# A change to a kernel

A Trainium2 kernel in Tile. Each change is traced through the code before it is run; then its result is given, and at the end why.

## The inputs

From the reference program:

~~~python
D_MODEL = 1024
BATCH = 1
SEQ = 256
DEPTH = 2
EPS = 1e-6
HEAD_DIM = 64
ATTN_Q_HEADS = 8
ATTN_KV_HEADS = 2
ATTN_GROUP = ATTN_Q_HEADS // ATTN_KV_HEADS
ATTN_WIDTH = ATTN_Q_HEADS * HEAD_DIM
KV_WIDTH = ATTN_KV_HEADS * HEAD_DIM
WINDOW = 128
ATTN_BLOCK = WINDOW
ROPE_THETA = 10000.0
SSM_HEADS = 8
SSM_HEAD_DIM = 64
SSM_WIDTH = SSM_HEADS * SSM_HEAD_DIM
SSM_GROUPS = 2
SSM_HEADS_PER_GROUP = SSM_HEADS // SSM_GROUPS
SSM_STATE = 128
CONV_WIDTH = 4
CONV_CH = SSM_WIDTH + 2 * SSM_GROUPS * SSM_STATE
CHUNK = 128
MIX_WIDTH = ATTN_WIDTH + SSM_WIDTH
IN_WIDTH = ATTN_WIDTH + 2 * KV_WIDTH + SSM_WIDTH + CONV_CH + SSM_HEADS
IN_SPLITS = [ATTN_WIDTH,
             ATTN_WIDTH + KV_WIDTH,
             ATTN_WIDTH + 2 * KV_WIDTH,
             ATTN_WIDTH + 2 * KV_WIDTH + SSM_WIDTH,
             ATTN_WIDTH + 2 * KV_WIDTH + SSM_WIDTH + CONV_CH]
FFN_DIM = 2816
N_EXPERTS = 8
TOP_K = 2
EXPERT_DIM = 3584
MOE_BLOCK = 256
N_DENSE = (DEPTH + 1) // 2
~~~

The reference program's inputs, by name, type and shape:

~~~text
x: float32 [1, 256, 1024]
c: float32 [1, 1024]
positions: int32 [1, 256]
ada_w: float32 [2, 1024, 6144]
ada_b: float32 [2, 6144]
norm_mix_g: float32 [2, 1024]
norm_ffn_g: float32 [2, 1024]
w_in: float32 [2, 1024, 2312]
w_out: float32 [2, 1024, 1024]
attn_sinks: float32 [2, 8]
conv_w: float32 [2, 4, 1024]
conv_b: float32 [2, 1024]
dt_bias: float32 [2, 8]
a_log: float32 [2, 8]
d_skip: float32 [2, 8]
ssm_norm_g: float32 [2, 512]
ffn_w_gate: float32 [1, 1024, 2816]
ffn_w_up: float32 [1, 1024, 2816]
ffn_w_down: float32 [1, 2816, 1024]
router_w: float32 [1, 1024, 8]
moe_w_gate: float32 [1, 8, 1024, 3584]
moe_w_up: float32 [1, 8, 1024, 3584]
moe_w_down: float32 [1, 8, 3584, 1024]
final_norm_g: float32 [1024]
~~~

## The kernel

This version passes the check below. Parts that the changes do not touch are left out, as marked.

~~~python
import numpy as np
from contextlib import ExitStack
import concourse.bass as bass
import concourse.tile as tile
from concourse import mybir
F32 = mybir.dt.float32
F32R = mybir.dt.float32r
I32 = mybir.dt.int32
U32 = mybir.dt.uint32
AF = mybir.ActivationFunctionType
OP = mybir.AluOpType
AX = mybir.AxisListType
P = 128
D = 1024
KT = D // P
T = 256
# ... lines 17 to 20 left out
NE = 8
# ... lines 22 to 24 left out
RAW = 2080
# ... lines 26 to 29 left out
def two_pi_parts():
    left = 2.0 * np.pi
    parts = []
# ... lines 33 to 40 left out
class Weight:
    def __init__(self, parts, nk, width):
        self.parts, self.half, self.width = parts, nk // 2, width
# ... lines 44 to 47 left out
    def hi(self, k, a=0, b=None):
        return self._at(0, k)[:, a:b]
    def lo(self, k, a=0, b=None):
        return self._at(1, k)[:, a:b]
class Stream:
    def __init__(self, nc, raw_pool, split_pool, units):
        self.nc, self.raw_pool, self.split_pool, self.units = nc, raw_pool, split_pool, units
        self.loaded = 0
        self.consumed = 0
        self.done = [False] * len(units)
        self.tiles = {}
        self.parts = {}
        self.next = 0
        self.split_to = 0
        self.split_unit = None
        self.split_half = 0
        self.split_count = 0
        self.used_count = 0
    def pump(self):
        while self.consumed < len(self.units) and self.done[self.consumed]:
            self.consumed += 1
        while self.loaded < len(self.units) and self.loaded < self.consumed + RAW_BUFS:
            u = self.units[self.loaded]
            t = self.raw_pool.tile([P, RAW], F32, name="raw")
            for a, b, src in u["loads"]:
                n = len(src.shape) - 1
                dst = t[:, a:b]
                if n == 2:
                    dst = dst.rearrange("p (k f) -> p k f", k=src.shape[1])
# ... lines 77 to 79 left out
    def _split(self):
# ... lines 81 to 92 left out
        hi = self.split_pool.tile([P, RAW // 2], F32R, name="hi")
        lo = self.split_pool.tile([P, RAW // 2], F32R, name="lo")
# ... lines 95 to 111 left out
        while j not in self.parts or len(self.parts[j]) < 2:
# ... lines 113 to 126 left out
def trunk(ctx, tc, x, c, positions, ada_w, ada_b, norm_mix_g, norm_ffn_g, w_in, w_out, attn_sinks,
# ... lines 128 to 130 left out
    V, A, G, PE = nc.vector, nc.scalar, nc.gpsimd, nc.tensor
    const = ctx.enter_context(tc.tile_pool(name="const", bufs=1))
    raw_pool = ctx.enter_context(tc.tile_pool(name="raws", bufs=RAW_BUFS))
    split_pool = ctx.enter_context(tc.tile_pool(name="splits", bufs=SPLIT_BUFS))
    act = ctx.enter_context(tc.tile_pool(name="act", bufs=1))
    psum = ctx.enter_context(tc.tile_pool(name="psum", bufs=1, space=bass.MemoryType.PSUM))
    def ps(tag):
        return psum.tile([P, 512], F32, name="ps_" + tag, tag=tag, bufs={"w": 3, "m": 3, "d": 1, "a": 1}[tag])
    def bcast_rows(src, n, off=0):
# ... lines 140 to 142 left out
        units.append(dict(kind="w", tag=tag, loads=loads, n=n))
    def add_cols(tag, w2d, c0, width):
        for kh in range(2):
            src = w2d[kh * 512:(kh + 1) * 512, c0:c0 + width].rearrange("(k p) f -> p k f", p=P)
            add_w(tag, [(0, 4 * width, src)], 4 * width)
    def add_rows(tag, w2d, r0, nrow):
        src = w2d[r0:r0 + nrow * P, :].rearrange("(k p) f -> p k f", p=P)
        add_w(tag, [(0, nrow * D, src)], nrow * D)
    def add_ada(l, g, k):
        units.append(dict(kind="raw", tag=("ada", l, g, k), n=2048,
                          loads=[(0, 2048, ada_w[l, k * P:(k + 1) * P, g * 2048:(g + 1) * 2048])]))
    WIN = [("bc", 1792, 520), ("x", 1280, 512), ("q", 0, 512), ("kv", 512, 256), ("z0", 768, 256), ("z1", 1024, 256)]
    def win_units(l):
        out_ = []
        for tag, c0, width in WIN:
            if width == 256:
                src = w_in[l, :, c0:c0 + width].rearrange("(k p) f -> p k f", p=P)
                out_.append(lambda s=src, t=tag: add_w((t, l), [(0, 8 * 256, s)], 8 * 256))
            else:
                for kh in range(2):
                    src = w_in[l, kh * 512:(kh + 1) * 512, c0:c0 + width].rearrange("(k p) f -> p k f", p=P)
                    out_.append(lambda s=src, t=tag, w=width: add_w((t, l), [(0, 4 * w, s)], 4 * w))
        return out_
    FCH = [(i * 512, min(512, FFN - i * 512)) for i in range((FFN + 511) // 512)]
    def ffn_units():
        out_ = []
        for ci, (c0, w) in enumerate(FCH):
            for half in range(0, w, 256):
                for wt, tag in ((ffn_w_gate[0], "g"), (ffn_w_up[0], "u")):
                    src = wt[:, c0 + half:c0 + half + 256].rearrange("(k p) f -> p k f", p=P)
                    out_.append(lambda s=src, t=tag: add_w((t, "ffn"), [(0, 2048, s)], 2048))
                src = ffn_w_down[0, c0 + half:c0 + half + 256, :].rearrange("(k p) f -> p k f", p=P)
                out_.append(lambda s=src: add_w(("d", "ffn"), [(0, 2048, s)], 2048))
        return out_
    def add_ada_half(l, part, k2):
        src = ada_w[l, k2 * 2 * P:(k2 + 1) * 2 * P, 4096 + part * D:4096 + (part + 1) * D].rearrange("(k p) f -> p k f", p=P)
        units.append(dict(kind="raw", tag=("adah", l, part, k2), n=2048, loads=[(0, 2048, src)]))
# ... lines 180 to 183 left out
    for k in range(KT):
# ... lines 185 to 187 left out
    for k in range(KT):
        add_ada(0, 1, k)
    for k2 in range(4):
        add_ada_half(0, 0, k2)
    wo_units(0)
    for k2 in range(4):
        add_ada_half(0, 1, k2)
    n_ffn = 3 * FFN // 256
    n_late = 3 * KT
    ada_at = [(i + 1) * n_late // n_ffn - i * n_late // n_ffn for i in range(n_ffn)]
    n = 0
    for i, f in enumerate(ffn_units()):
        f()
        for _ in range(ada_at[i]):
            add_ada(1, n // KT, n % KT)
            n += 1
    for f in win_units(1):
        f()
    wo_units(1)
    def add_down(e, ch):
        for hf in range(2):
# ... lines 209 to 214 stand in the diff
            if pend_d is not None:
                add_down(*pend_d)
            pend_d = (e, ch)
    add_down(*pend_d)
    S = Stream(nc, raw_pool, split_pool, units)
    xtok = act.tile([P, 2, D], F32, name="xtok", tag="A8")
    for b in range(2):
        nc.sync.dma_start(xtok[:, b, :], x[0, b * P:(b + 1) * P, :])
    rows1 = act.tile([P, P], F32, name="rows1", tag="sq", bufs=3)
    rows2 = act.tile([P, P], F32, name="rows2", tag="sq", bufs=3)
    o = 0
    col = {}
    for nm, t, n in (("nmg", norm_mix_g, 16), ("nfg", norm_ffn_g, 16), ("ng", ssm_norm_g, 8),
                     ("cb", conv_b, 16), ("cw", conv_w, 64), ("fg", final_norm_g, 8)):
        src = bass.AP(tensor=t.tensor, offset=t.offset, ap=[[P, n], [1, P]])
        nc.scalar.dma_start(rows1[o:o + n, :], src)
# ... lines 231 to 235 left out
    small = const.tile([P, 4, DEPTH * 8], F32)
# ... lines 237 to 239 left out
    pos_i = const.tile([P, 2], I32)
    nc.scalar.dma_start(pos_i, bass.AP(tensor=positions.tensor, offset=positions.offset, ap=[[1, P], [P, 2]]))
    ifr = const.tile([P, 32], F32)
    nc.scalar.dma_start(ifr, bcast_rows(inv_freq, 32))
    rw = const.tile([P, KT, NE], F32)
    nc.scalar.dma_start(rw, router_w[0].rearrange("(k p) e -> p k e", p=P))
    jp = const.tile([P, P], F32)
    G.iota(jp, pattern=[[1, P]], base=0, channel_multiplier=-1, allow_small_or_imprecise_dtypes=True)
    iota_t = const.tile([P, T], F32)
    G.iota(iota_t, pattern=[[1, T]], base=0, channel_multiplier=0, allow_small_or_imprecise_dtypes=True)
    ident = const.tile([P, P], F32)
    V.tensor_scalar(ident, jp, 0.0, None, op0=OP.is_equal)
    tri = const.tile([P, P], F32)
    V.tensor_scalar(tri, jp, 0.0, None, op0=OP.is_ge)
    before = const.tile([P, P], F32)
    V.tensor_scalar(before, jp, 0.0, None, op0=OP.is_gt)
    BF = mybir.dt.bfloat16
    amask2 = const.tile([P, 2, T], BF)
    amask4 = const.tile([P, 4, P], BF)
    dmask4 = const.tile([P, 4, P], BF)
    identb = const.tile([P, P], BF)
# ... lines 261 to 267 left out
    ones = const.tile([P, P], F32)
    V.memset(ones, 1.0)
    sel4 = const.tile([P, 1], F32)
    V.memset(sel4, 1.0 / 32.0)
    tok1 = const.tile([P, 2], F32)
    G.iota(tok1, pattern=[[P, 2]], base=1, channel_multiplier=1, allow_small_or_imprecise_dtypes=True)
    vt = const.tile([P, P], F32)
    p = ps("w")
    PE.transpose(p[:, 0:P], rows1, ident)
    PE.transpose(p[:, P:P + 104], rows2[0:104, :], ident[0:104, 0:104])
    V.tensor_copy(vt, p[:, 0:P])
    adab = const.tile([P, 96], F32)
    V.tensor_copy(adab, p[:, P + 8:P + 104])
    aneg = const.tile([P, DEPTH * 8], F32)
    A.activation(aneg, alog_bc, AF.Exp)
    V.tensor_scalar(aneg, aneg, -1.0, None, op0=OP.mult)
    ct = const.tile([P, KT], F32)
    A.activation(ct, p[:, P:P + 8], AF.Silu)
    xT = const.tile([P, KT, T], F32)
    for b in range(2):
        for h in range(2):
            p = ps("w")
            for k in range(4):
                PE.transpose(p[:, k * P:(k + 1) * P], xtok[:, b, (4 * h + k) * P:(4 * h + k + 1) * P], ident)
            V.tensor_copy(xT[:, 4 * h:4 * h + 4, b * P:(b + 1) * P], p.rearrange("p (k t) -> p k t", k=4))
    cs2 = const.tile([P, 2, 2, 64], F32)
    posf = const.tile([P, 2], F32)
# ... lines 295 to 299 left out
    for w_ in range(2):
# ... lines 301 to 303 left out
        V.tensor_scalar(kk, ang, 1.0 / (2.0 * np.pi), quarter, op0=OP.mult, op1=OP.add)
        V.tensor_scalar(kk, kk, MAGIC, -MAGIC, op0=OP.add, op1=OP.add)
        r = act.tile([P, 2, 32], F32, name="rr", tag="t1c")
        V.scalar_tensor_tensor(r, kk, -tp[0], ang, op0=OP.mult, op1=OP.add)
        for part in tp[1:]:
            V.scalar_tensor_tensor(r, kk, -part, r, op0=OP.mult, op1=OP.add)
        lim = 3.1415925
        V.tensor_scalar(r, r, quarter * 2.0 * np.pi, lim, op0=OP.add, op1=OP.min)
        V.tensor_scalar(r, r, -lim, None, op0=OP.max)
        if w_ == 0:
            A.activation(cs2[:, 0, :, 0:32], r, AF.Sin)
            V.tensor_copy(cs2[:, 0, :, 32:64], cs2[:, 0, :, 0:32])
# ... lines 316 to 325 stand in the diff
        j, t = S.take_raw(("ada", l, g, k))
        if k == 0:
            ada_ps[0] = ps("a")
        p = ada_ps[0]
        for i in range(4):
            PE.matmul(p[32 * i:32 * i + 32, :], ct[:, k:k + 1].to_broadcast([P, 32]), t[:, i * 512:(i + 1) * 512],
                      start=(k == 0), stop=(k == KT - 1))
        S.release(j)
        if k == KT - 1:
            ada_out(l, g, p)
    ada_acc = {}
    def ada_late(l, g, k):
        j, t = S.take_raw(("ada", l, g, k))
        if k == 0:
            ada_acc[g] = act.tile([P, 2048], F32, name="adacc", tag=("A8", "B8", "xbc")[g])
# ... lines 341 to 344 left out
        if k == KT - 1:
# ... lines 346 to 349 left out
    def ada_out(l, g, p):
        r = act.tile([P, 512], F32, name="adar", tag="adar")
        A.activation(r, p, AF.Copy)
        p2 = ps("a")
        for i in range(4):
            PE.transpose(p2[:, i * P:(i + 1) * P], r[:, i * P:(i + 1) * P], ident)
# ... lines 356 to 358 left out
    def ada_half(l, part, k2):
        j, t = S.take_raw(("adah", l, part, k2))
        if k2 == 0:
            ada_ps[0] = ps("a")
        p = ada_ps[0]
        for k in range(2):
            kk = k2 * 2 + k
            for i in range(2):
                q = k * 2 + i
                PE.matmul(p[32 * q:32 * q + 32, :], ct[:, kk:kk + 1].to_broadcast([P, 32]),
                          t[:, k * D + i * 512:k * D + (i + 1) * 512], start=(k2 == 0), stop=(k2 == 3))
        S.release(j)
        if k2 == 3:
# ... lines 372 to 378 left out
            dst = modT[l][:, o0:o0 + 8].rearrange("p (c j) -> p c j", c=2)
            V.tensor_tensor(dst, pv[:, 0:2, :], adab[:, l * 48 + o0:l * 48 + o0 + 8].rearrange("p (c j) -> p c j", c=2), op=OP.add)
            V.tensor_tensor(dst, pv[:, 2:4, :], dst, op=OP.add)
    def mod(l, i):
        return modT[l][:, i * 8:(i + 1) * 8]
# ... lines 384 to 399 left out
    class Norm:
        def __init__(self):
            self.p = None
        def add(self, k):
            if self.p is None:
                self.p = ps("m")
            sq = act.tile([P, T], F32, name="sq", tag="sq", bufs=3)
            A.activation(sq, xT[:, k, :], AF.Square)
            i = k % 4
            PE.matmul(self.p[32 * i:32 * i + 32, 0:T], ones[:, 0:32], sq, start=(k < 4), stop=(k >= 4))
        def rstd(self):
            part = act.tile([P, T], F32, name="npart", tag="kT")
            A.activation(part, self.p[:, 0:T], AF.Copy)
            p2 = ps("m")
            for b in range(2):
                PE.matmul(p2[:, b:b + 1], part[:, b * P:(b + 1) * P], sel4, start=True, stop=True)
            return rsqrt(p2[:, 0:2], 1.0 / D, 2, "n")
        def rstd_bc(self):
            y = self.rstd()
            p3 = ps("m")
            for b in range(2):
                PE.matmul(p3[:, b * P:(b + 1) * P], y[:, b:b + 1].to_broadcast([P, P]), ident, start=True, stop=True)
            return p3[:, 0:T]
    def make_amp(l, which):
        amp = act.tile([P, KT], F32, name="amp", tag="amp", bufs=2)
# ... lines 425 to 431 stand in the diff
        sh = mod(l, 3 * which)
        for k in range(KT):
# ... lines 434 to 441 stand in the diff
        PE.matmul(o_, s_hi, m_hi, start=start, stop=False, skip_group_check=True)
        PE.matmul(o_, s_hi, m_lo, start=False, stop=False, skip_group_check=True)
        PE.matmul(o_, s_lo, m_hi, start=False, stop=stop, skip_group_check=True)
    chains = []
    def spawn(gen):
        chains.append([gen, 0])
    def tick(n=1):
        for _ in range(n):
            for ch in list(chains):
                if ch[1] > 0:
                    ch[1] -= 1
                    continue
# ... lines 454 to 458 left out
    def drain():
        while chains:
            tick()
    def feat_tile(l, h, tag, width, extra):
        hi, lo = h
        b0, b1 = ps("w"), ps("w")
        bx = ps("m") if extra else None
        for kh in range(2):
            w = S.take((tag, l), 4)
            for hf in range(2):
                if extra:
                    for k in (2 * hf, 2 * hf + 1):
                        kk_ = kh * 4 + k
                        mm3(bx[0:8, 0:T], w.hi(k, 512, 520), w.lo(k, 512, 520), hi[:, kk_, :], lo[:, kk_, :],
                            kk_ == 0, kk_ == KT - 1)
                for i in range(4):
                    b = (b0, b1)[i // 2][:, (i % 2) * T:(i % 2 + 1) * T]
                    for k in (2 * hf, 2 * hf + 1):
                        kk_ = kh * 4 + k
                        mm3(b, w.hi(k, i * P, (i + 1) * P), w.lo(k, i * P, (i + 1) * P), hi[:, kk_, :], lo[:, kk_, :],
                            kk_ == 0 and i % 2 == 0, kk_ == KT - 1)
# ... lines 480 to 484 left out
    def tok_tile(l, h, tag, width):
        hi, lo = h
        bs = [ps("w"), ps("w")]
        nk = 2048 // width
        for kh in range(KT // nk):
            w = S.take((tag, l), nk)
            for hf in range(2):
                for b in range(2):
                    for k in range(hf * nk // 2, (hf + 1) * nk // 2):
                        kk_ = kh * nk + k
# ... lines 495 to 505 left out
    def mixer(l, h):
        xbc = act.tile([P, 8, T], F32, name="xbc", tag="xbc")
# ... lines 508 to 526 left out
        hp = act.tile([P, 512], F32, name="hp", tag="hp")
        dt = dv[:, 5, :]
        def rope(src, nh, b, dst):
# ... lines 530 to 539 left out
            if nh == 8:
                dv_, a_, b_ = (t.rearrange(f, g=2, d=64) for t, f in ((dst, "p (i g d) -> p g i d"),
# ... lines 542 to 547 left out
        def k_chain(bs):
# ... lines 549 to 556 left out
            late["kT"] = act.tile([P, T], F32, name="kT", tag="kT")
            A.activation(late["kT"], p[:, 0:T], AF.Copy)
            ready.add("k")
        def attn_unit(n, g, hf):
            kT = late["kT"]
            nk = T if n else P
            nh = 2 if n else 4
            sm = act.tile([P, 512], F32, name="sm", tag="sm", bufs=4)
# ... lines 565 to 567 left out
            PE.matmul(bk, identb, (amask2 if n else amask4).rearrange("p a b -> p (a b)"), start=True, stop=False,
                      skip_group_check=True)
# ... lines 570 to 575 left out
            mx, es, rs, rd = (st[:, i_, 0:nh] for i_ in range(4))
# ... lines 577 to 592 left out
            p_ = ps("m")
# ... lines 594 to 638 left out
        def conv(b0, b1, base):
            for i in range(4):
                src = (b0, b1)[i // 2][:, (i % 2) * T:(i % 2 + 1) * T]
# ... lines 642 to 711 left out
        def decay(ch, g):
            bc = ps("m")
            PE.matmul(bc, identb, dmask4.rearrange("p a b -> p (a b)"), start=True, stop=False, skip_group_check=True)
            for h4 in range(4):
                hh = ch * 8 + g * 4 + h4
                PE.matmul(bc[:, h4 * P:(h4 + 1) * P], dta[:, hh:hh + 1].to_broadcast([P, P]), tri, start=False, stop=True,
                          skip_group_check=True)
# ... lines 719 to 721 left out
            for h4 in range(4):
                hh = ch * 8 + g * 4 + h4
# ... lines 724 to 773 left out
        def ssm_out(g):
# ... lines 775 to 787 left out
            p_ = ps("m")
            for i in range(2):
                for ch in range(2):
                    o_ = i * T + ch * P
                    PE.transpose(p_[:, o_:o_ + P], yg[:, ch, i * P:(i + 1) * P], ident)
# ... lines 793 to 795 left out
            for i in range(2):
                m_ = 4 + g * 2 + i
                gcol = vt[:, col["ng"] + l * 4 + g * 2 + i:][:, 0:1]
                A.activation(mhi[:, m_, :], p_[:, i * T:(i + 1) * T], AF.Copy, scale=gcol)
                V.scalar_tensor_tensor(mlo[:, m_, :], p_[:, i * T:(i + 1) * T], gcol, mhi[:, m_, :].bitcast(F32),
                                       op0=OP.mult, op1=OP.subtract)
# ... lines 802 to 806 left out
        spawn(k_chain(tok_tile(l, h, "kv", 256)))
        for g in range(2):
            spawn(ssm_out(g))
            spawn(mix_chain(g))
        for g in range(2):
            bz = tok_tile(l, h, f"z{g}", 256)
            for b in range(2):
                A.activation(zs[:, b, g * 256:(g + 1) * 256], bz[b][:, 0:256], AF.Silu)
            ready.add(("z", g))
        mhi = act.tile([P, KT, T], F32R, name="mx_hi", tag="act_hi")
        mlo = act.tile([P, KT, T], F32R, name="mx_lo", tag="act_lo")
# ... lines 818 to 830 stand in the diff
                for m_ in range(8):
                    b = banks[m_ // 2][:, (m_ % 2) * T:(m_ % 2 + 1) * T]
                    mm3(b, w.hi(k, m_ * P, (m_ + 1) * P), w.lo(k, m_ * P, (m_ + 1) * P), mhi[:, kk_, :], mlo[:, kk_, :],
                        n == 0 and k == 0 and m_ % 2 == 0, last)
# ... lines 835 to 840 stand in the diff
                tick()
        assert not chains
    def ffn(h, fill):
        hi, lo = h
        fill = list(fill)
        dn = [ps("w"), ps("w"), ps("w"), ps("d")]
        nh = FFN // 256
        count = [0]
        def filler():
            count[0] += 1
            for _ in range(ada_at[count[0] - 1]):
                fill.pop(0)()
        def proj(tag, i):
            b = ps("m")
            w = S.take((tag, "ffn"), 8)
            for hf in range(2):
                for m_ in range(2):
                    for k in range(4 * hf, 4 * hf + 4):
                        mm3(b[:, m_ * T:(m_ + 1) * T], w.hi(k, m_ * P, (m_ + 1) * P), w.lo(k, m_ * P, (m_ + 1) * P),
                            hi[:, k, :], lo[:, k, :], k == 0 and m_ == 0, k == KT - 1)
                S.used()
            filler()
            return b
        def down(i, hh, hl):
            w = S.take(("d", "ffn"), 2)
            for k in range(2):
                for m_ in range(8):
                    mm3(dn[m_ // 2][:, (m_ % 2) * T:(m_ % 2 + 1) * T], w.hi(k, m_ * P, (m_ + 1) * P),
                        w.lo(k, m_ * P, (m_ + 1) * P), hh[:, k, :], hl[:, k, :],
                        i == 0 and k == 0 and m_ % 2 == 0, i == nh - 1 and k == 1)
                S.used()
            filler()
        for i in range(nh):
            g = proj("g", i)
            u = proj("u", i)
            sg = act.tile([P, 512], F32, name="sg", tag="rm", bufs=2)
            A.activation(sg, g, AF.Silu)
            V.tensor_tensor(sg, sg, u, op=OP.mult)
            hh = act.tile([P, 2, T], F32R, name="hh", tag="mt", bufs=2)
            hl = act.tile([P, 2, T], F32R, name="hl", tag="pt", bufs=2)
            sgv = sg.rearrange("p (a b) -> p a b", a=2)
            A.activation(hh, sgv, AF.Copy)
            V.tensor_tensor(hl, sgv, hh.bitcast(F32), op=OP.subtract)
            down(i, hh, hl)
        assert not fill
        return dn
    def overflow(cnt_i, slot, gfull, htok_h, htok_l):
        ecol = act.tile([P, 1], F32, name="ecol", tag="ecol")
        V.memset(ecol, 0.0)
        cnt = nc.values_load(cnt_i[0:1, 0:1], min_val=0, max_val=T)
        with tc.If(cnt > CAP):
            with tc.For_i(0, NE, 1) as e:
                overflow_expert(e, ecol, slot, gfull, htok_h, htok_l)
    def overflow_expert(e, ecol, slot, gfull, htok_h, htok_l):
# ... lines 895 to 899 left out
        oh = act.tile([P, 2, P], F32, name="ooh", tag="kr")
# ... lines 901 to 906 left out
        V.tensor_scalar(ecol, ecol, 1.0, None, op0=OP.add)
        p_ = ps("m")
        for b in range(2):
            PE.matmul(p_[:, 0:2], oh[:, b, :], mvo[:, b, :], start=(b == 0), stop=(b == 1))
        info = act.tile([P, 2], F32, name="oinfo", tag="oinfo")
        V.tensor_copy(info, p_[:, 0:2])
        xg = act.tile([P, KT, P], F32, name="oxg", tag="act_hi")
        for k in range(KT):
            p_ = ps("m")
            n = 0
            for src in (htok_h, htok_l):
                for b in range(2):
                    PE.matmul(p_[:, 0:P], src[:, b, k * P:(k + 1) * P].bitcast(F32), oh[:, b, :], start=(n == 0), stop=(n == 3))
                    n += 1
            V.tensor_copy(xg[:, k, :], p_[:, 0:P])
        def load(w, r0, c0):
            t = act.tile([P, 512], F32, name="ow", tag="rm", bufs=2)
# ... lines 924 to 926 left out
        for ch in range(7):
            gu = []
            for w in (moe_w_gate, moe_w_up):
                b = ps("w")
                for k in range(KT):
                    PE.matmul(b, xg[:, k, :], load(w, k * P, ch * 512), start=(k == 0), stop=(k == KT - 1))
                gu.append(b)
            sg = act.tile([P, 512], F32, name="osg", tag="mt", bufs=2)
            A.activation(sg, gu[0], AF.Silu)
            V.tensor_tensor(sg, sg, gu[1], op=OP.mult)
            p_ = ps("m")
            for j in range(4):
                PE.transpose(p_[:, j * P:(j + 1) * P], sg[:, j * P:(j + 1) * P], ident)
            ht = act.tile([P, 512], F32, name="oht_", tag="pt", bufs=2)
            V.tensor_copy(ht, p_)
            for j in range(4):
                for n in range(2):
                    PE.matmul(y[n], ht[:, j * P:(j + 1) * P], load(moe_w_down, ch * 512 + j * P, n * 512),
                              start=(ch == 0 and j == 0), stop=(ch == 6 and j == 3))
        ys = []
        for n in range(2):
            ys.append(act.tile([P, 512], F32, name="oys", tag="qr", bufs=2))
            V.tensor_scalar(ys[n], y[n], info[:, 1:2], None, op0=OP.mult)
        oht = act.tile([P, T], F32, name="ooht", tag="kT")
        V.tensor_scalar(info[:, 0:1], info[:, 0:1], -1.0, None, op0=OP.add)
        V.tensor_scalar(oht, iota_t, info[:, 0:1], None, op0=OP.is_equal)
        for m_ in range(KT):
# ... lines 954 to 1066 stand in the diff
            for j in range(4):
                PE.transpose(p_[:, j * P:(j + 1) * P], sg[:, j * P:(j + 1) * P], ident)
            hh = act.tile([P, 4, P], F32R, name="hh", tag="mt", bufs=2)
            hl = act.tile([P, 4, P], F32R, name="hl", tag="pt", bufs=2)
            pv = p_.rearrange("p (j s) -> p j s", j=4)
            A.activation(hh, pv, AF.Copy)
            V.tensor_tensor(hl, pv, hh.bitcast(F32), op=OP.subtract)
            return hh, hl
        def down(e, ch, y, hh, hl):
            for hf in range(2):
                w = S.take(("d", e), 2)
                for k in range(2):
                    for n_ in range(2):
                        j = hf * 2 + k
                        mm3(y[n_], hh[:, j, :], hl[:, j, :], w.hi(k, n_ * 512, (n_ + 1) * 512),
                            w.lo(k, n_ * 512, (n_ + 1) * 512), ch == 0 and j == 0, ch == 6 and j == 3)
                    S.used()
        def combine(e, y):
            gcol = inf[:, e, 1:2]
            yh, yl = [], []
            for n_ in range(2):
                yh.append(act.tile([P, 512], F32R, name="yh", tag="sm", bufs=4))
                yl.append(act.tile([P, 512], F32R, name="yl", tag="sm", bufs=4))
                A.activation(yh[n_], y[n_], AF.Copy, scale=gcol)
                V.scalar_tensor_tensor(yl[n_], y[n_], gcol, yh[n_].bitcast(F32), op0=OP.mult, op1=OP.subtract)
            oht = act.tile([P, T], F32R, name="oht", tag="kr")
            idx = act.tile([P, 1], F32, name="idx", tag="idx")
            V.tensor_scalar(idx, inf[:, e, 0:1], -1.0, None, op0=OP.add)
            V.tensor_scalar(oht, iota_t, idx, None, op0=OP.is_equal)
            def piece(m2):
                p_ = ps("m")
                for k in range(2):
                    m_ = m2 * 2 + k
                    c0 = m_ % 4 * P
                    PE.matmul(p_[:, k * T:(k + 1) * T], yh[m_ // 4][:, c0:c0 + P], oht, start=True, stop=False)
                    PE.matmul(p_[:, k * T:(k + 1) * T], yl[m_ // 4][:, c0:c0 + P], oht, start=False, stop=True)
                for k in range(2):
                    m_ = m2 * 2 + k
# ... lines 1105 to 1124 stand in the diff
                V.tensor_tensor(sg, sg, u, op=OP.mult)
                if prev is not None:
                    _, pe_, pch, py = prev
                    down(pe_, pch, py, hh, hl)
                    if pch == 6:
# ... lines 1130 to 1137 stand in the diff
        hh, hl = transp(prev[0])
        down(prev[1], prev[2], prev[3], hh, hl)
        return combine(prev[1], prev[3])
    norm = Norm()
    for k in range(KT):
        norm.add(k)
    for k in range(KT):
        ada_step(0, 0, k)
    amp = make_amp(0, 0)
    h = modulate(norm, 0, 0, amp)
    m = mixer(0, h)
    for k in range(KT):
        ada_step(0, 1, k)
        tick()
    for k2 in range(4):
        ada_half(0, 0, k2)
        tick()
    norm = Norm()
    out_proj(0, m, norm)
    amp = make_amp(0, 1)
    h = modulate(norm, 0, 1, amp)
    for k2 in range(4):
        ada_half(0, 1, k2)
    dn = ffn(h, [lambda n=n: ada_late(1, n // KT, n % KT) for n in range(n_late)])
    norm = Norm()
    for m_ in range(8):
        V.scalar_tensor_tensor(xT[:, m_, :], dn[m_ // 2][:, (m_ % 2) * T:(m_ % 2 + 1) * T], mod(0, 5)[:, m_:m_ + 1],
                               xT[:, m_, :], op0=OP.mult, op1=OP.add)
        norm.add(m_)
    amp = make_amp(1, 0)
# ... lines 1168 to 1178 stand in the diff
        norm.add(2 * m2)
        norm.add(2 * m2 + 1)
    fgb = act.tile([P, D], F32, name="fgb", tag="B8")
    nc.scalar.dma_start(fgb, bcast_rows(final_norm_g, D))
    rt = norm.rstd()
    ot = act.tile([P, 2, D], F32, name="ot", tag="A8")
    for b in range(2):
        for hf in range(2):
            p_ = ps("w")
            for k in range(4):
                PE.transpose(p_[:, k * P:(k + 1) * P], xT[:, hf * 4 + k, b * P:(b + 1) * P], ident)
            sl = slice(hf * 512, (hf + 1) * 512)
            V.scalar_tensor_tensor(ot[:, b, sl], p_, rt[:, b:b + 1], fgb[:, sl], op0=OP.mult, op1=OP.mult)
            nc.sync.dma_start(out[0, b * P:(b + 1) * P, sl], ot[:, b, sl])
# ... lines 1193 to 1197 left out
def kernel(**inputs):
# ... lines 1199 to 1202 left out
    for name in _INS:
        a = np.ascontiguousarray(inputs[name])
        arrays["in_" + name] = a
        args.append(nc.dram_tensor("in_" + name, a.shape, mybir.dt.from_np(a.dtype), kind="ExternalInput").ap())
    f = inv_freq_table()
    arrays["in_inv_freq"] = f
    args.append(nc.dram_tensor("in_inv_freq", f.shape, mybir.dt.from_np(f.dtype), kind="ExternalInput").ap())
    args.append(nc.dram_tensor("out_0", (1, T, D), F32, kind="ExternalOutput").ap())
# ... lines 1211 to 1214 left out
~~~

## The check

Each version is built for the chip and then run in the instruction-level simulator with its race detector on. The run must end, and the outputs must be finite and agree with the reference within bounds. A version can fail by a data race, a semaphore race, a deadlock, NaN or inf, wrong values, a read of memory that it has not written, or a refusal by the build. The simulator fills memory that was never written with NaN and refuses most reads of bytes that still belong to an earlier tile. Tile gives a tile its slot at its first write; tiles of one tag take their slots in the order in which the code first writes them, while other ready work may be reordered; a deadlock over slots is found when the kernel is built. The race detector takes semaphore waits and drains, with what follows from them, as order. Queue order serves between TensorE's matmuls and transposes, except in the row-tile case below; on another engine it does not order a compute instruction's write after an earlier compute instruction's read, whatever the distance. It also counts as data races, when nothing orders them, two engines on one PSUM bank and 32-partition quadrant, reads included; two matmuls from different row tiles of one tiling mode into one bank and quadrant; and two Pool instructions in which different Q7 cores both read or both write the same 16 partitions, the cores being counted from each operand's start partition. A wait on an engine's compute instruction covers its earlier compute instructions. Most reads of SBUF or PSUM bytes last written under another tensor's name are refused, padding included.

## Change 1, to the kernel above

~~~diff
--- before.py
+++ after.py
@@ -209,6 +209,9 @@
             add_rows(("d", e), moe_w_down[0, e], ch * 512 + hf * 256, 2)
     pend_d = None
     for e in range(NE):
+        if e == 4:
+            add_down(*pend_d)
+            pend_d = None
         for ch in range(7):
             for wt, tag in ((moe_w_gate, "g"), (moe_w_up, "u")):
                 add_cols((tag, e), wt[0, e], ch * 512, 512)
@@ -316,10 +319,6 @@
         else:
             A.activation(cs2[:, 1, :, 32:64], r, AF.Sin)
             V.tensor_scalar(cs2[:, 1, :, 0:32], cs2[:, 1, :, 32:64], -1.0, None, op0=OP.mult)
-    rwh = const.tile([P, KT, NE], F32R)
-    rwl = const.tile([P, KT, NE], F32R)
-    A.activation(rwh, rw, AF.Copy)
-    V.tensor_tensor(rwl, rw, rwh.bitcast(F32), op=OP.subtract)
     modT = [const.tile([P, 48], F32, name=f"modT{l}") for l in range(DEPTH)]
     ada_ps = {}
     def ada_step(l, g, k):
@@ -425,7 +424,7 @@
         g = vt[:, col["nmg" if which == 0 else "nfg"] + l * 8:][:, 0:8]
         V.scalar_tensor_tensor(amp, mod(l, 3 * which + 1), 1.0, g, op0=OP.add, op1=OP.mult)
         return amp
-    def modulate(norm, l, which, amp, full=None):
+    def modulate(norm, l, which, amp):
         r = norm.rstd_bc()
         hi = act.tile([P, KT, T], F32R, name="act_hi", tag="act_hi")
         lo = act.tile([P, KT, T], F32R, name="act_lo", tag="act_lo")
@@ -434,8 +433,6 @@
             t = act.tile([P, T], F32, name="nt", tag="sq", bufs=3)
             V.scalar_tensor_tensor(t, xT[:, k, :], amp[:, k:k + 1], r, op0=OP.mult, op1=OP.mult)
             A.activation(hi[:, k, :], t, AF.Identity, bias=sh[:, k:k + 1])
-            if full is not None:
-                V.tensor_scalar(full[:, k, :], t, sh[:, k:k + 1], None, op0=OP.add)
             V.scalar_tensor_tensor(lo[:, k, :], t, sh[:, k:k + 1], hi[:, k, :].bitcast(F32), op0=OP.add, op1=OP.subtract)
         return hi, lo
     def mm3(o_, s_hi, s_lo, m_hi, m_lo, start, stop):
@@ -818,13 +815,15 @@
         mixed.extend((mhi, mlo))
         ready.add("win")
         return mhi, mlo, ready
-    def out_proj(l, m, norm):
+    def out_proj(l, m, norm, route=None):
         mhi, mlo, ready = m
         banks = [ps("w"), ps("w"), ps("w"), ps("d")]
         for n, kp in enumerate(WO_ORDER):
             while (("mix", kp) if kp < 2 else ("ssm", kp - 2)) not in ready:
                 tick()
             w = S.take(("wo", l), 2)
+            if n == 3 and route:
+                route.prepare()
             for k in range(2):
                 kk_ = 2 * kp + k
                 last = n == 3 and k == 1
@@ -835,6 +834,8 @@
                     if last:
                         V.scalar_tensor_tensor(xT[:, m_, :], b, mod(l, 2)[:, m_:m_ + 1], xT[:, m_, :], op0=OP.mult, op1=OP.add)
                         norm.add(m_)
+                        if route:
+                            route.add(m_)
                     if m_ == 3:
                         tick()
                 S.used()
@@ -954,113 +955,145 @@
             p_ = ps("m")
             PE.matmul(p_[:, 0:T], ys[m_ // 4][:, m_ % 4 * P:(m_ % 4 + 1) * P], oht, start=True, stop=True)
             V.scalar_tensor_tensor(xT[:, m_, :], p_[:, 0:T], mod(1, 5)[:, m_:m_ + 1], xT[:, m_, :], op0=OP.mult, op1=OP.add)
-    def moe(h, hfull):
-        hi, lo = h
-        lg = ps("m")
-        n = 0
-        for k in range(KT):
-            for a_, b_ in ((rwh, hi), (rwh, lo), (rwl, hi), (rwl, lo)):
-                PE.matmul(lg[0:8, 0:T], a_[:, k, :], b_[:, k, :], start=(n == 0), stop=(n == 4 * KT - 1))
-                n += 1
-        lgs = act.tile([8, T], F32, name="lgs", tag="kT")
-        V.tensor_copy(lgs, lg[0:8, 0:T])
-        lt = ps("m")
-        for b in range(2):
-            PE.transpose(lt[:, b * 8:(b + 1) * 8], lgs[:, b * P:(b + 1) * P], ident[0:8, 0:8])
+    class Route:
+        def __init__(self, amp, norm):
+            self.amp, self.norm = amp, norm
+        def prepare(self):
+            amp, sh = self.amp, mod(1, 3)
+            xr = act.tile([P, 2, KT, P], F32, name="xr", tag="xbc")
+            self.diag, self.shb = xr[:, 0], xr[:, 1].rearrange("p k f -> p (k f)")
+            V.tensor_tensor(self.diag, ident[:, None, :].to_broadcast([P, KT, P]), amp[:, :, None].to_broadcast([P, KT, P]),
+                            op=OP.mult)
+            self.rwa = act.tile([P, KT, NE], F32, name="rwa", tag="rwa")
+            V.tensor_tensor(self.rwa, rw, amp[:, :, None].to_broadcast([P, KT, NE]), op=OP.mult)
+            self.lb = act.tile([P, NE], F32, name="lb", tag="lb")
+            self.mv = act.tile([P, 2, NE, 2], F32, name="mv", tag="mv")
+            V.tensor_copy(self.mv[:, :, :, 0], tok1[:, :, None].to_broadcast([P, 2, NE]))
+            lb_ps = ps("a")
+            for k in range(KT):
+                PE.matmul(lb_ps[:, 0:NE], sh[:, k:k + 1].to_broadcast([P, P]), rw[:, k, :], start=(k == 0), stop=(k == KT - 1))
+            V.tensor_copy(self.lb, lb_ps[:, 0:NE])
+            for hf in range(2):
+                p_ = ps("m")
+                for k in range(4):
+                    kk_ = hf * 4 + k
+                    PE.matmul(p_[:, k * P:(k + 1) * P], sh[:, kk_:kk_ + 1].to_broadcast([P, P]), ident, start=True, stop=True)
+                A.activation(self.shb[:, hf * 512:(hf + 1) * 512], p_, AF.Copy)
+            self.lg = ps("a")
+            self.xp = []
+        def add(self, k):
+            for b in range(2):
+                PE.matmul(self.lg[:, b * NE:(b + 1) * NE], xT[:, k, b * P:(b + 1) * P], self.rwa[:, k, :],
+                          start=(k == 0 and b == 0), stop=(k == KT - 1), skip_group_check=True)
+            if k % 4 == 3:
+                hf = k // 4
+                for b in range(2):
+                    p_ = ps("d" if hf and b else "w")
+                    for j in range(4):
+                        PE.matmul(p_[:, j * P:(j + 1) * P], xT[:, hf * 4 + j, b * P:(b + 1) * P], self.diag[:, hf * 4 + j, :],
+                                  start=True, stop=True)
+                    self.xp.append((hf, b, p_))
+    def moe(route):
+        r = route.norm.rstd()
         lo8 = act.tile([P, 2, NE], F32, name="lo8", tag="lo8")
-        V.tensor_copy(lo8, lt[:, 0:16].rearrange("p (b e) -> p b e", b=2))
+        mx = act.tile([P, 2, 8], F32, name="mx8", tag="mx8")
+        ix = act.tile([P, 2, 8], U32, name="ix8", tag="ix8")
+        fx = act.tile([P, 2, 2], F32, name="fx", tag="fx")
+        gg = act.tile([P, 2, 2], F32, name="gg", tag="gg")
+        dd = act.tile([P, 3, 2], F32, name="dd", tag="dd")
+        oh8 = act.tile([P, 2, 2, NE], F32, name="oh8", tag="oh8")
+        og8 = act.tile([P, 2, 2, NE], F32, name="og8", tag="og8")
         gfull = act.tile([P, 2, NE], F32, name="gfull", tag="gfull")
         msk = act.tile([P, 2, NE], F32, name="msk", tag="msk")
         slot = act.tile([P, 2, NE], F32, name="slot", tag="slot")
         for b in range(2):
-            mx = act.tile([P, 8], F32, name="mx8", tag="mx8", bufs=2)
-            ix = act.tile([P, 8], U32, name="ix8", tag="ix8", bufs=2)
-            fx = act.tile([P, 2], F32, name="fx", tag="fx", bufs=2)
-            gg = act.tile([P, 4], F32, name="gg", tag="gg", bufs=2)
-            oh = act.tile([P, 2, NE], F32, name="oh8", tag="oh8", bufs=2)
-            V.max(mx, lo8[:, b, :])
-            V.max_index(ix, mx, lo8[:, b, :])
-            V.tensor_copy(fx, ix[:, 0:2])
-            V.tensor_tensor(gg[:, 0:1], mx[:, 1:2], mx[:, 0:1], op=OP.subtract)
-            A.activation(gg[:, 1:2], gg[:, 0:1], AF.Exp)
-            V.tensor_scalar(gg[:, 0:1], gg[:, 1:2], 1.0, None, op0=OP.add)
-            V.reciprocal(gg[:, 2:3], gg[:, 0:1])
-            V.tensor_tensor(gg[:, 3:4], gg[:, 1:2], gg[:, 2:3], op=OP.mult)
-            for j in range(2):
-                V.tensor_scalar(oh[:, j, :], iota_t[:, 0:NE], fx[:, j:j + 1], None, op0=OP.is_equal)
-            V.tensor_tensor(msk[:, b, :], oh[:, 0, :], oh[:, 1, :], op=OP.add)
-            V.tensor_scalar(gfull[:, b, :], oh[:, 0, :], gg[:, 2:3], None, op0=OP.mult)
-            V.scalar_tensor_tensor(gfull[:, b, :], oh[:, 1, :], gg[:, 3:4], gfull[:, b, :], op0=OP.mult, op1=OP.add)
+            V.scalar_tensor_tensor(lo8[:, b, :], route.lg[:, b * NE:(b + 1) * NE], r[:, b:b + 1], route.lb, op0=OP.mult, op1=OP.add)
+        for b in range(2):
+            V.max(mx[:, b, :], lo8[:, b, :])
+        for b in range(2):
+            V.max_index(ix[:, b, :], mx[:, b, :], lo8[:, b, :])
+        V.tensor_copy(fx, ix[:, :, 0:2])
+        V.tensor_tensor(oh8, iota_t[:, None, None, 0:NE].to_broadcast([P, 2, 2, NE]), fx[:, :, :, None].to_broadcast([P, 2, 2, NE]),
+                        op=OP.is_equal)
+        V.tensor_tensor(msk, oh8[:, :, 0, :], oh8[:, :, 1, :], op=OP.add)
         pp = ps("m")
         PE.matmul(pp[:, 0:8], before, msk[:, 0, :], start=True, stop=True)
         PE.matmul(pp[:, 8:16], before, msk[:, 1, :], start=True, stop=False)
         PE.matmul(pp[:, 8:16], ones, msk[:, 0, :], start=False, stop=True)
         PE.matmul(pp[:, 16:24], ones, msk[:, 0, :], start=True, stop=False)
         PE.matmul(pp[:, 16:24], ones, msk[:, 1, :], start=False, stop=True)
+        V.tensor_tensor(slot, pp[:, 0:16].rearrange("p (b e) -> p b e", b=2), msk, op=OP.mult)
+        V.scalar_tensor_tensor(slot, msk, -1.0, slot, op0=OP.add, op1=OP.add)
+        htok_h = act.tile([P, 2, D], F32R, name="htok_h", tag="A8")
+        htok_l = act.tile([P, 2, D], F32R, name="htok_l", tag="B8")
+        for hf, b, p_ in route.xp:
+            sl = slice(hf * 512, (hf + 1) * 512)
+            t = act.tile([P, 512], F32, name="ht", tag="sm", bufs=4)
+            V.scalar_tensor_tensor(t, p_, r[:, b:b + 1], route.shb[:, sl], op0=OP.mult, op1=OP.add)
+            A.activation(htok_h[:, b, sl], t, AF.Copy)
+            V.tensor_tensor(htok_l[:, b, sl], t, htok_h[:, b, sl].bitcast(F32), op=OP.subtract)
+        V.tensor_tensor(dd[:, 0, :], mx[:, :, 1], mx[:, :, 0], op=OP.subtract)
+        A.activation(dd[:, 1, :], dd[:, 0, :], AF.Exp)
+        V.tensor_scalar(dd[:, 0, :], dd[:, 1, :], 1.0, None, op0=OP.add)
+        V.reciprocal(gg[:, :, 0], dd[:, 0, :])
+        V.tensor_tensor(gg[:, :, 1], dd[:, 1, :], gg[:, :, 0], op=OP.mult)
+        V.tensor_tensor(og8, oh8, gg[:, :, :, None].to_broadcast([P, 2, 2, NE]), op=OP.mult)
+        V.tensor_tensor(gfull, og8[:, :, 0, :], og8[:, :, 1, :], op=OP.add)
+        mv = route.mv
+        V.tensor_copy(mv[:, :, :, 1], gfull)
         cmax = act.tile([P, 1], F32, name="cmax", tag="cmax")
         V.tensor_reduce(cmax, pp[:, 16:24], axis=AX.X, op=OP.max)
         cnt_i = act.tile([P, 1], I32, name="cnt_i", tag="cnt_i")
         V.tensor_copy(cnt_i, cmax)
-        V.tensor_tensor(slot, pp[:, 0:16].rearrange("p (b e) -> p b e", b=2), msk, op=OP.mult)
-        V.scalar_tensor_tensor(slot, msk, -1.0, slot, op0=OP.add, op1=OP.add)
-        htok_h = act.tile([P, 2, D], F32R, name="htok_h", tag="A8")
-        htok_l = act.tile([P, 2, D], F32R, name="htok_l", tag="B8")
-        for b in range(2):
-            for hf in range(2):
-                p_ = ps("w")
-                for k in range(4):
-                    PE.transpose(p_[:, k * P:(k + 1) * P], hfull[:, hf * 4 + k, b * P:(b + 1) * P], ident)
-                sl = slice(hf * 512, (hf + 1) * 512)
-                A.activation(htok_h[:, b, sl], p_, AF.Copy)
-                V.tensor_tensor(htok_l[:, b, sl], p_, htok_h[:, b, sl].bitcast(F32), op=OP.subtract)
         inf = act.tile([P, NE, 2], F32, name="inf", tag="inf")
-        mv = act.tile([P, 2, NE, 2], F32, name="mv", tag="mv")
-        for b in range(2):
-            V.tensor_copy(mv[:, b, :, 1], gfull[:, b, :])
-            V.tensor_scalar(mv[:, b, :, 0], gfull[:, b, :], 0.0, tok1[:, b:b + 1], op0=OP.mult, op1=OP.add)
         def onehot(e):
             oh = act.tile([P, 2, 2, P], F32R, name="oh", tag="hp")
-            for b in range(2):
-                for q in range(2):
+            for q in range(2):
+                for b in range(2):
                     V.tensor_scalar(oh[:, b, q, :], iota_t[:, 0:P], slot[:, b, e + q:e + q + 1], None, op0=OP.is_equal)
+            return oh
+        def info(e, oh):
             p_ = ps("m")
             for q in range(2):
                 for b in range(2):
                     PE.matmul(p_[:, q * 2:q * 2 + 2], oh[:, b, q, :].bitcast(F32), mv[:, b, e + q, :],
                               start=(b == 0), stop=(b == 1))
             V.tensor_copy(inf[:, e:e + 2, :], p_[:, 0:4].rearrange("p (q c) -> p q c", q=2))
-            return oh
         xgh = act.tile([P, KT, 2, P], F32R, name="act_hi", tag="act_hi")
         xgl = act.tile([P, KT, 2, P], F32R, name="act_lo", tag="act_lo")
-        def gather(oh):
-            n_ = 0
+        def gather_part(oh, k2):
             for src, dst in ((htok_h, xgh), (htok_l, xgl)):
-                for k2 in range(4):
-                    p_ = ps("m")
-                    for k in range(2):
-                        f = k2 * 2 + k
-                        for b in range(2):
-                            PE.matmul(p_[:, k * T:(k + 1) * T], src[:, b, f * P:(f + 1) * P],
-                                      oh[:, b].rearrange("p q s -> p (q s)"), start=(b == 0), stop=(b == 1))
-                    d_ = dst[:, k2 * 2:k2 * 2 + 2].rearrange("p k q s -> p (k q s)")
-                    if n_ % 2:
-                        V.tensor_copy(d_, p_)
-                    else:
-                        A.activation(d_, p_, AF.Copy)
-                    n_ += 1
+                p_ = ps("m")
+                for k in range(2):
+                    f = k2 * 2 + k
+                    for b in range(2):
+                        PE.matmul(p_[:, k * T:(k + 1) * T], src[:, b, f * P:(f + 1) * P],
+                                  oh[:, b].rearrange("p q s -> p (q s)"), start=(b == 0), stop=(b == 1))
+                d_ = dst[:, k2 * 2:k2 * 2 + 2].rearrange("p k q s -> p (k q s)")
+                if dst is xgl:
+                    V.tensor_copy(d_, p_)
+                else:
+                    A.activation(d_, p_, AF.Copy)
+        def gather(e, oh):
+            return [lambda k2=k2: gather_part(oh, k2) for k2 in range(4)] + [lambda: info(e, oh)]
         pend = []
         def step_pend():
             if pend:
                 pend.pop(0)()
-        def proj(tag, e, b):
+        def proj(tag, e, b, parts=()):
             q = e % 2
+            parts = list(parts)
             for kh in range(2):
                 w = S.take((tag, e), 4)
                 for k in range(4):
                     kk_ = kh * 4 + k
+                    if parts and k % 2 == 0:
+                        parts.pop(0)()
                     mm3(b, xgh[:, kk_, q, :], xgl[:, kk_, q, :], w.hi(k), w.lo(k), kk_ == 0, kk_ == KT - 1)
                     if k % 2:
                         S.used()
+            while parts:
+                parts.pop(0)()
             step_pend()
         def transp(sg):
             p_ = ps("m")
@@ -1105,20 +1138,31 @@
                     V.scalar_tensor_tensor(xT[:, m_, :], p_[:, k * T:(k + 1) * T], mod(1, 5)[:, m_:m_ + 1], xT[:, m_, :],
                                            op0=OP.mult, op1=OP.add)
             return [lambda m2=m2: piece(m2) for m2 in range(4)]
-        overflow(cnt_i, slot, gfull, htok_h, htok_l)
-        oh = onehot(0)
-        gather(oh)
         prev = None
         y = None
         for e in range(NE):
+            parts = ()
+            if e == 4:
+                while pend:
+                    step_pend()
+                hh, hl = transp(prev[0])
+                down(prev[1], prev[2], prev[3], hh, hl)
+                for f in combine(prev[1], prev[3]):
+                    f()
+                prev = None
+                overflow(cnt_i, slot, gfull, htok_h, htok_l)
+            if e in (0, 4):
+                parts = gather(e, onehot(e))
             for ch in range(7):
                 g = ps("w")
-                proj("g", e, g)
+                proj("g", e, g, parts)
+                parts = ()
                 if prev is not None:
                     hh, hl = transp(prev[0])
                 u = ps("w")
                 proj("u", e, u)
-                if e % 2 and ch == 6 and e + 1 < NE:
+                ahead = ch == 6 and e in (1, 5)
+                if ahead:
                     oh = onehot(e + 1)
                 sg = act.tile([P, 512], F32, name="sg", tag="rm", bufs=2)
                 A.activation(sg, g, AF.Silu)
@@ -1130,8 +1174,9 @@
                         pend.extend(combine(pe_, py))
                 if ch == 0:
                     y = (ps("d"), ps("a"))
-                if e % 2 and ch == 6 and e + 1 < NE:
-                    gather(oh)
+                if ahead:
+                    for f in gather(e + 1, oh):
+                        f()
                 prev = (sg, e, ch, y)
         while pend:
             step_pend()
@@ -1168,11 +1213,9 @@
     h = modulate(norm, 1, 0, amp)
     m = mixer(1, h)
     norm = Norm()
-    out_proj(1, m, norm)
-    amp = make_amp(1, 1)
-    hfull = act.tile([P, KT, T], F32, name="hfull", tag="xbc")
-    h = modulate(norm, 1, 1, amp, full=hfull)
-    last = moe(h, hfull)
+    route = Route(make_amp(1, 1), norm)
+    out_proj(1, m, norm, route)
+    last = moe(route)
     norm = Norm()
     for m2, f in enumerate(last):
         f()
~~~

### Trace

1. The hunks, in order.
 - Units: at `e == 4` the pending down unit is added early and `pend_d` becomes None.
 - Constants: `rwh` and `rwl` go (const, 256 B each per partition).
 - `modulate`: the `full` output goes.
 - `out_proj`: takes `route`; calls `route.prepare()` at n == 3 and `route.add(m_)` after each `norm.add(m_)`.
 - `Route` is new: `xr` on tag "xbc"; `rwa`, `lb`, `mv`; PSUM "a" twice, "m" twice, "w" three times, "d" once.
 - `moe(route)`: batched top-2, `htok_h`/`htok_l` from `route.xp`, mv column 1, gather split into parts, `proj` taking parts.
 - Expert loop: `overflow` moves from before the loop to `e == 4`; the gather for e = 0 and e = 4 goes into `proj`, for e = 2 and e = 6 it comes ahead.
 - Tail: `make_amp(1, 1)` moves before `out_proj(1, ...)`; `hfull` goes.

2. Stream order. For e = 3, ch = 6 the units are g, u, down(3,5), with `pend_d` = (3,6). At e = 4 comes down(3,6), then g(4,0), u(4,0) with no down, then g(4,1), u(4,1), down(4,0). The consumer at e = 4 runs `down(prev[1], ...)` with prev = (sg, 3, 6, y), sets `prev = None`, then takes g(4,0) and u(4,0) and skips the down. The last unit, down(7,6), meets the last `down`. The orders agree.

3. PSUM in `out_proj(1)`. The banks are w, w, w, d. At m_ = 3, hf = 0 asks for two "w" tiles: banks[0] (m_ 0, 1) and banks[1] (m_ 2, 3), whose last reads are the residual updates already written for m_ = 0 to 3. At m_ = 7, b = 0 takes "w", free after the m_ = 5 update, and b = 1 takes `ps("d" if hf and b else "w")` = "d", free after m_ = 7. No bank is asked for before its last user is in the program. On "a", `lb_ps` is copied to `lb` before `lg` is first written.

4. Is `lg` accumulated properly with two column ranges in one bank? `start=(k == 0 and b == 0)` clears the bits of the whole bank once. The b = 1 range at k = 0 finds clear bits and overwrites; later k add. The Trainium skill's PSUM page gives exactly this idiom for groups with disjoint columns, and the columns are 0:8 and 8:16. The output covers 128 partitions, so all quadrants are cleared.

5. Arithmetic. The logits are r·Σ x·(amp·rw) + Σ sh·rw, which equals router times (x·r·amp + sh). `diag` is ident scaled per partition by amp, so xTᵀ·diag gives x·amp by token; `shb` is sh broadcast along the tokens. `rstd()` yields [P, 2], per token, as the final norm also uses it. These values agree with the removed path.

6. Legality of the new operands. The `scalar_tensor_tensor` calls on `route.lg` and `p_` have one PSUM input each, the others in SBUF. `oh8` and `og8` have three free dimensions, within the three-dimensional pattern named for this opcode. `mv[..., 0]` is written in `prepare` and `mv[..., 1]` from `gfull`, before `info` reads either. No Pool instruction is added.

7. Tag "xbc". `xr` is first written at n == 3. The `while` has by then waited for that kp's mix or ssm entry, and earlier n for theirs. The bodies of the chains are left out, so the last reader of mixer's `xbc` cannot be quoted; nothing printed reads it later. `diag` and `shb` are last read in route's matmuls and in the htok loop. No printed conflict.

8. The parts in `proj`. Part 0 (features 0, 1) is popped before kk_ = 0, part 1 before kk_ = 2, part 2 before 4, part 3 before 6; `info` runs after the loop. Every `xgh[:, kk_]` is written before its read. For e = 2 the gather follows the last projection of e = 1. Fine.

9. Tags across the moved `overflow`. Which tiles live on both sides of it at e = 4, and does its body ask for their slots? `overflow_expert` has `xg = act.tile([P, KT, P], F32, name="oxg", tag="act_hi")`, with no bufs of its own, and the pool is `tc.tile_pool(name="act", bufs=1)`. So "act_hi" has one slot. `moe` has `xgh = act.tile([P, KT, 2, P], F32R, name="act_hi", tag="act_hi")`, made once before `gather_part`.

10. The life of `xgh`, by program order.
 - e = 0, `proj("g", 0, ...)`: `gather_part` writes `xgh`. This first write gives it the only "act_hi" slot, after `mhi` has left it.
 - e = 0 to 3: `xgh` is read by `mm3`, and rewritten at e = 1, ch = 6 for e = 2.
 - e = 4: `overflow(...)`, where `V.tensor_copy(xg[:, k, :], p_[:, 0:P])` is the first write of `oxg`.
 - e = 4, `gather(e, onehot(e))`: parts write `xgh` again, the same tile object held by the closure. Reads follow up to e = 7.

11. Could the slot be free in time? A tile's release depends on all its accessors. Those of `xgh` include the writes at e = 4 and e = 6 and the reads up to e = 7, all after `overflow` in the code. `oxg` needs the slot inside `with tc.If(cnt > CAP)`, which is scheduled as one unit. The write of `oxg` thus waits for the release of `xgh`.

12. Could the later accesses of `xgh` simply go first? They depend on the overflow block through other tiles. Both update `xT`: overflow with `V.scalar_tensor_tensor(xT[:, m_, :], ...)`, and the `piece` of e = 4 does the same afterwards. The stages also share single-slot tags: overflow's `oh` and combine's `oht` are both "kr", and tiles of one tag are first written in code order. The combines for e = 4 to 7 therefore stand behind overflow, and the down projections that feed them reuse "mt" and "pt", whose first writes inside overflow come earlier in order. So the projections of e = 4 cannot run to the end without overflow, and overflow cannot start without their last read. That closes a cycle.

13. Does the run-time condition matter? `cnt > CAP` may never hold, but the instructions of the block are in the program and need slots when it is built. In the version before, `xgh` was created ahead but first written in `gather(oh)` after `overflow`, so `oxg` held the slot first and gave it up. The move reverses this and adds an access on each side.

14. The remaining tags in overflow. "rm", "mt", "pt", "qr", "kT" and "kr" serve tiles whose use for e ≤ 3 is finished: pending pieces are run out, and `down` and `combine` of expert 3 are emitted before the call. `htok_h`, `htok_l`, `slot` and `gfull` are only read. "act_lo" is not asked for by any printed line of overflow. The conflict is on "act_hi" alone.

15. Weighing. Route and the batched routing trace clean on the printed lines, and space shrinks slightly. The slot cycle on "act_hi" lies on every schedule and is met at build, before any simulated value. The forecast is a deadlock: `oxg` waits for `xgh`, whose last uses stand behind the overflow block.

Verdict before the run: it deadlocks (chance of passing: 4 in 100).

### Result

The version deadlocked.

~~~text
DeadlockException: Deadlock detected!
Tile fgb_14931 (needed by I-14932, InstDMACopy from kernel.py::1225) is waiting for a slot of tag 'B8' of pool 'act' (bufs=1); all of that tag's slots are held by htok_l_5441.
Tile oh_12615 (needed by I-12616, InstTensorScalarPtr from kernel.py::1053) is waiting for a slot of tag 'hp' of pool 'act' (bufs=1); all of that tag's slots are held by oh_10568.
Tile hi_10614 (needed by I-10616, InstActivation from kernel.py::95) is waiting for a slot of tag 'hi' (without tag= or offset=, a tile's tag is its name) of pool 'splits' (bufs=5); all of that tag's slots are held by hi_10592, hi_9769, hi_9779, hi_9791, hi_9801.
Tile oxg_9898 (needed by I-9863, BassTileConditionalBlock from kernel.py::892) is waiting for a slot of tag 'act_hi' of pool 'act' (bufs=1); all of that tag's slots are held by act_hi_5471.
Tile raw_10618 (needed by I-10619, InstDMACopy from kernel.py::77) is waiting for a slot of tag 'raw' (without tag= or offset=, a tile's tag is its name) of pool 'raws' (bufs=8); all of that tag's slots are held by raw_9629, raw_9651, raw_9683, raw_9705, raw_9730, raw_9752, raw_9783, raw_9805.
If the tiles on a line above must be live at the same time, raise bufs= for their tag or give some of them another tag.
  line 1254, in kernel: with tile.TileContext(nc) as tc, ExitStack() as ctx:
~~~

## Trying a fix

Steps 9 to 13 found this fault: `oxg_9898`, needed by the block `I-9863` (line 892), waits for the single "act_hi" slot held by `act_hi_5471`, which is `xgh`. The `fgb`, `oh`, `hi` and `raw` lines queue behind it. A slot not live across `overflow` is needed; "xbc" qualifies.

~~~diff
--- before.py
+++ after.py
@@ -912,5 +912,5 @@
         info = act.tile([P, 2], F32, name="oinfo", tag="oinfo")
         V.tensor_copy(info, p_[:, 0:2])
-        xg = act.tile([P, KT, P], F32, name="oxg", tag="act_hi")
+        xg = act.tile([P, KT, P], F32, name="oxg", tag="xbc")
         for k in range(KT):
             p_ = ps("m")
~~~

The last printed holder of "xbc" is `xr`, last read in the `htok` loop before the experts, so `oxg` no longer needs the slot of `xgh`. It takes 4096 of that tag's 8192 bytes per partition, adding no space. The remaining risks are a left-out tile of `overflow_expert` on a tag now live across the call, such as "mv" or "act_lo", and a fault in the routing that the deadlock hid. Neither shows in the message. Chance of passing: 84 in 100.

The patched version passed the check.

The run confirms that moving `oxg` to "xbc" cures the deadlock for the check, and that the two doubts in the forecast, tags of left-out tiles and a hidden routing fault, did not come true there; the patched version was not run on a chip. It gives up no part of the change and no printed overlap. Another place to mend is `moe`, with a fresh `xgh` tile that the gathers and projections after `overflow` use. `xgl` needs no fresh tile, since the patched version passes with it live across the call.

## Why change 1 failed

A tile gives up its slot only after all its accessors, and a tag with one slot has no other to offer. Here the later accesses of `xgh` cannot come before the block: `gather_part` takes its PSUM "m" tiles after those of `overflow_expert` in the code, and tiles of one tag are first written in code order. Before the change, the call of `overflow` stood ahead of the first gather, so `xgh`, though already created, had not yet been written and held no slot.

On a chip. The build stops while the instructions are being ordered, so no program exists and nothing reaches a chip.

The trace in hindsight. Steps 9 to 11 and 13 decided it, and they hold but for one detail. Step 11 speaks of "the writes at e = 4 and e = 6". The latter write is issued at e = 5, ch = 6, for expert 6, since `ahead = ch == 6 and e in (1, 5)`.

Step 12's path from later expert work back to overflow follows from the printed tags, such as "mt", "pt" and "kr", and from code order; the message names the slots, not that path. Step 7 rested on left-out lines of the chains. The patched version keeps `Route`, its "xbc" tile, the `lg` accumulation and the stream order, and passes, which settles those doubts for the check.

To carry over. When code that takes a slot of a tag is moved, check whether tiles of that tag that are accessed both before and after it hold all the tag's slots there. If they do, and their later accesses must come after the moved code, it needs a tag with a free slot at that point or a higher `bufs=`, or the later accesses need a fresh tile.
